# A change to a kernel

A Trainium2 kernel in raw Bass. Each change is traced through the code before it is run; then its result is given, and at the end why.

## The inputs

From the reference program:

~~~python
D_MODEL = 1024
BATCH = 1
SEQ = 1024
DEPTH = 1
DEC_BATCH = 1
DEC_SEQ = 32
PAST_LEN = 128
CHUNK = 64
Q_BLOCK = 128
T_BLOCK = 256
N_MEM = 256
EPS = 1e-6
NEG_INF = -1e30
MLA_HEADS = 8
MLA_Q_LORA = 384
MLA_KV_LORA = 256
MLA_NOPE = 64
MLA_ROPE = 32
MLA_V = 64
ROPE_THETA = 10000.0
MLA_SCALE = (MLA_NOPE + MLA_ROPE) ** -0.5
DIFF_HEADS = 8
DIFF_DH = 32
DIFF_V = 2 * DIFF_DH
DIFF_SCALE = DIFF_DH ** -0.5
MEM_HEADS = 4
MEM_DH = 128
MEM_SCALE = MEM_DH ** -0.5
PEER_HEADS = 8
PEER_NKEYS = 128
PEER_EXPERTS = PEER_NKEYS * PEER_NKEYS
PEER_DKEY = 256
PEER_HALF = PEER_DKEY // 2
PEER_TOPK = 16
BR_A = MLA_HEADS * MLA_V
BR_B = DIFF_HEADS * DIFF_V
BR_M = MEM_HEADS * MEM_DH
IN_SIZES = (MLA_Q_LORA, MLA_KV_LORA, MLA_ROPE, DIFF_HEADS * 2 * DIFF_DH, DIFF_HEADS * 2 * DIFF_DH, BR_B, BR_M)
IN_WIDTH = MLA_Q_LORA + MLA_KV_LORA + MLA_ROPE + 3 * DIFF_HEADS * 2 * DIFF_DH + BR_M
kernel_name = "streaming_hybrid_mla_diffattn_peer_step"
~~~

The reference program's inputs, by name, type and shape:

~~~text
x_prompt: float32 [1, 1024, 1024]
x_sample: float32 [1, 32, 1024]
cache_mla_ckv: float32 [1, 1, 128, 256]
cache_mla_krope: float32 [1, 1, 128, 32]
cache_diff_k: float32 [1, 1, 128, 8, 64]
cache_diff_v: float32 [1, 1, 128, 8, 64]
cache_mem_k: float32 [1, 1, 256, 4, 128]
cache_mem_v: float32 [1, 1, 256, 4, 128]
mem_prompt: float32 [1, 256, 1024]
norm_mix: float32 [1, 1024]
w_in: float32 [1, 1024, 2720]
mla_q_norm: float32 [1, 384]
w_uq: float32 [1, 384, 768]
mla_kv_norm: float32 [1, 256]
w_uk: float32 [1, 256, 512]
w_uv: float32 [1, 256, 512]
diff_lq1: float32 [1, 32]
diff_lk1: float32 [1, 32]
diff_lq2: float32 [1, 32]
diff_lk2: float32 [1, 32]
diff_subln: float32 [1, 64]
norm_mem: float32 [1, 1024]
w_mem_kv: float32 [1, 1024, 1024]
w_br_a: float32 [1, 512, 1024]
w_br_b: float32 [1, 512, 1024]
w_br_m: float32 [1, 512, 1024]
w_gate: float32 [1, 1024, 3072]
b_gate: float32 [1, 3072]
w_o: float32 [1, 1024, 1024]
norm_ffn: float32 [1, 1024]
peer_wq: float32 [1, 1024, 2048]
peer_subkeys: float32 [1, 8, 2, 128, 128]
peer_u: float32 [1, 16384, 1024]
peer_v: float32 [1, 16384, 1024]
norm_final: float32 [1024]
~~~

## The kernel

This version passes the check below. Parts that the changes do not touch are left out, as marked.

~~~python
import itertools
import math
from contextlib import ExitStack
import numpy as np
import concourse.bass as bass
from concourse import mybir
F32 = mybir.dt.float32
I32 = mybir.dt.int32
U32 = mybir.dt.uint32
ALU = mybir.AluOpType
ACT = mybir.ActivationFunctionType
AX = mybir.AxisListType.X
P = 128
D = 1024
DC = D // P
SEQ, DEC, PAST = 1024, 32, 128
TOK = SEQ + DEC
TILES = -(-TOK // P)
ROWS = TILES * P
PAD_ROWS = ROWS + 2 * P
CACHE = ROWS
KEYS = ROWS + PAST
MEM = 256
EPS = 1e-6
HEADS = 8
NOPE, ROPE, VD = 64, 32, 64
QK = NOPE + ROPE
MASKED = QK + SEQ // P
Q_LORA, KV_LORA = 384, 256
BR = 512
DDH = 32
MEM_HEADS, MDH = 4, 128
MLA_SCALE = QK ** -0.5
DIFF_SCALE = DDH ** -0.5
MEM_SCALE = MDH ** -0.5
CHUNK = 64
TOPK = 16
KEY_TILES = SEQ // P
SAMPLE = KEY_TILES
SAMPLE_KEYS = PAST + DEC
LAM_INIT = 0.8 - 0.6
PAIRS = HEADS // 2
BRANCHES = 3
QUERY = 2 * P
LOWEST = -3.0e38
HIGHEST = 3.0e38
Z_CQ, Z_KV = 0, Q_LORA
Z_DQ = Q_LORA + KV_LORA + ROPE
Z_DK, Z_DV, Z_MQ = Z_DQ + BR, Z_DQ + 2 * BR, Z_DQ + 3 * BR
HALF_BR = BR // 2
A_CHUNKS = [(Z_CQ, Q_LORA), (Z_KV, KV_LORA + ROPE)]
A_CHUNKS += [(lo + HALF_BR * i, HALF_BR) for lo in (Z_DQ, Z_MQ, Z_DK, Z_DV) for i in range(2)]
class Span:
    def __init__(self, i, tiles, place):
        self.i, self.tiles, self.nt, self.place = i, list(tiles), len(tiles), place
        self.sample = SAMPLE in tiles
        self.prompt = self.nt - self.sample
        self.rows = [min(P, TOK - t * P) for t in tiles]
        self.lo, self.n, self.width = place * P, sum(self.rows), self.nt * P
        self.keys = (max(t for t in tiles if t < SAMPLE) + 1) * P
# ... lines 61 to 67 stand in the diff
          if name != "memory" or sp.i == 0]
AT = {stage: i for i, stage in enumerate(STAGES)}
def sums(counts):
    return [sum(counts[:i]) for i in range(len(counts))]
def slope(h):
    return 2.0 ** (-8.0 * (h + 1) / HEADS)
def reach(eng, sem, value, base=0):
    if value > 0:
        eng.wait_ge(sem, base + value)
class InputsOrder:
    def __init__(self, sp):
        nt = sp.nt
        wide = [("dq", b) for b in range(4)] + [("mq", b) for b in range(4)]
        for name in ("dk", "dv"):
            for half in range(2):
                for i in range(nt):
                    wide.append((name, 2 * i + half))
        narrow = [(name, i) for i in range(nt) for name in ("lat", "ups", "heads")]
        self.units = []
        for k in range(max(len(wide), len(narrow))):
            self.units += wide[k:k + 1] + narrow[k:k + 1]
        for i in range(nt):
            self.units.insert(self.units.index(("dv", 2 * i)), ("dkturn", i))
        mm = [(name, i) for i in range(nt) for name in ("cq", "kv")]
        turn = [("h", 2 * i + j) for i in range(nt) for j in range(2)]
        for name, i in self.units:
            if name == "ups":
                mm += [(part, i) for part in ("q0", "q1", "k", "v")]
            elif name in ("dq", "mq", "dk", "dv"):
                mm.append((name, i))
            elif name == "lat":
                turn += [("cqT", i), ("kvT", i)]
            elif name == "heads":
                turn += [("kT", 2 * i), ("kT", 2 * i + 1), ("qT", 2 * i), ("qT", 2 * i + 1)]
            else:
                turn.append(("dkT", i))
        self.mm = {key: n for n, key in enumerate(mm)}
        self.turn = {key: n for n, key in enumerate(turn)}
        self.on_dve = [key[0] in ("cq", "kv") for key in mm]
        self.taken = [sum(d == self.on_dve[n] for d in self.on_dve[:n + 1]) for n in range(len(mm))]
        self.by_act = len(mm) - sum(self.on_dve)
        self.by_dve = sum(self.on_dve)
        self.turns, self.mms = len(turn), len(mm)
        self.chunk_end = []
        for c in range(len(A_CHUNKS)):
            if c < 2:
                key = (("cq", "kv")[c], nt - 1)
            else:
                name, half = ("dq", "mq", "dk", "dv")[(c - 2) // 2], (c - 2) % 2
                key = (name, 2 * half + 1) if name in ("dq", "mq") else (name, 2 * (nt - 1) + half)
            self.chunk_end.append(self.mm[key])
class AttendOrder:
    BLOCKS = 4
    def __init__(self, sp):
        self.nt, self.jobs, self.slots = sp.nt, [], []
        for g in range(PAIRS):
            for kind, heads in (("mla", 2), ("diff", 2), ("mem", 1)):
                for u in range(heads):
                    for t in sp.tiles:
                        keys = MEM if kind == "mem" else (t + 1) * P if t < KEY_TILES else SAMPLE_KEYS
                        self.jobs.append((g, kind, u, t, keys, len(self.slots)))
                        self.slots += [kind] * (2 if kind == "diff" else 1)
        self.n = len(self.jobs) // PAIRS
        self.last = {k: max(i for i, j in enumerate(self.jobs[:self.n]) if j[1] == k) for k in ("mla", "diff", "mem")}
        self.o_groups = 1
        assert sp.nt <= self.BLOCKS
        self.turn, self.o_turn, self.turns = {}, {}, 0
        for j in range(len(self.jobs) + 2):
            if j < len(self.jobs):
                self.turn[j] = self.turns
                self.turns += self.groups(j)
            if j % self.n == 1 and j > self.n:
                self.o_turn[j // self.n - 1] = self.turns
                self.turns += 3 * self.o_groups
        self.mixed = list(itertools.accumulate(int(j[1] == "diff") for j in self.jobs))
        self.shifted = list(itertools.accumulate(int(k == "diff") for k in self.slots))
        self.k_in = 48 if sp.sample else 16
        self.mems = 1 + sp.sample
    def groups(self, j):
        return -(-self.jobs[j][4] // (self.BLOCKS * P))
    def slots_of(self, j):
        return 2 if self.jobs[j][1] == "diff" else 1
# ... lines 150 to 152 left out
D_UNITS = (DC // 2) * UNITS
O_WIDTH = {"mla": VD, "diff": VD, "mem": MDH}
# ... lines 155 to 166 left out
GROUP = [(at, t, h) for at, t in enumerate(ORDER) for h in range(2 if t == SAMPLE else HEADS)]
FIRST = [next(n for n, g in enumerate(GROUP) if g[0] == at) for at in range(TILES)] + [GROUPS_ALL]
H2_LOADED = [sum(64 if t == SAMPLE else 16 for t in ORDER[at % 2:at + 1:2]) for at in range(TILES)]
PIECES = [sum(64 if t == SAMPLE else 256 for t in ORDER[:at]) for at in range(TILES + 1)]
def span_of(t):
    return next(sp for sp in SPANS if t in sp.tiles)
def tile_end(at):
    return FIRST[at + 1] * TOPK - 1 + V_LAG
class Kernel:
# ... lines 176 to 180 left out
    def memory(self):
        nc = self.nc
        self.top = 0
        def sb(ctx, name, shape, dt=F32):
            n = math.prod(shape[1:])
            self.top += n
# ... lines 187 to 194 left out
        self.q_scale = keep("q_scale", [P, PAIRS])
        self.cs = keep("cs", [P, TILES, ROPE])
        self.g_q, self.g_kv = keep("g_q", [P, Q_LORA]), keep("g_kv", [P, KV_LORA])
        self.b_gate = keep("b_gate", [P, BRANCHES, DC])
        self.g_o, self.neg_lam = keep("g_o", [P, VD]), keep("neg_lam", [P, 1])
        self.lam_sum, self.lam_exp, self.subln = keep("lam_sum", [P, 2]), keep("lam_exp", [P, 2]), keep("subln", [P, VD])
        self.A, self.C, self.D, self.E, self.F = [], [], [], [], []
        with ExitStack() as ctx:
            self.A.append(self.inputs_memory(ctx, SPANS[0], sb))
            self.lam_in, self.lam_junk = sb(ctx, "lam_in", [P, 4, DDH]), sb(ctx, "lam_junk", [P, 2, DDH])
            self.B = self.memory_memory(ctx, sb)
            self.k_mask = self.B["subT"][0:KEY_TILES, :, :].rearrange("p b n -> p (b n)")[:, 0:KEYS]
            self.q_mask = self.B["memT"][0:KEY_TILES, :, :, :].rearrange("p k c n -> p (k c n)")[:, 0:ROWS]
        self.experts_memory(keep)
        for sp in SPANS:
            above_hT = 0
            if sp.i:
                above_hT = self.top + DC * sp.width
                with ExitStack() as ctx:
                    self.A.append(self.inputs_memory(ctx, sp, sb))
            with ExitStack() as outer:
                first = sb(outer, f"DF_w{sp.i}", [P, DC, 2 * P]), sb(outer, f"DF_w_br{sp.i}", [P, 4, 2 * P])
                with ExitStack() as ctx:
                    self.pad(ctx, f"C_over_hT{sp.i}", above_hT, sb)
                    self.C.append(self.attend_memory(ctx, sp, sb))
                    above_attend = self.top
                with ExitStack() as ctx:
                    h2T = sb(ctx, f"h2T{sp.i}", [P, DC, sp.n])
                    self.F.append(self.score_memory(ctx, sp, sb, first))
                with ExitStack() as ctx:
                    fits = 2 if above_hT - self.top >= 2 * sp.n else 0
                    gate = [sb(ctx, f"D_gate{sp.i}_{k}", [P, sp.n]) for k in range(fits)]
                    self.pad(ctx, f"D_over_hT{sp.i}", above_hT, sb)
                    hT = sb(ctx, f"D_hT{sp.i}", [P, DC, sp.n]) if sp.i else None
                    mergedT = sb(ctx, f"mergedT{sp.i}", [P, DC, sp.n])
                    with ExitStack() as inner:
                        self.D.append(self.merge_memory(inner, sp, sb, first, above_attend, hT, gate))
                    with ExitStack() as inner:
                        self.E.append(self.out_memory(inner, sp, sb))
                self.D[-1]["mergedT"], self.C[-1]["oT"] = mergedT, self.D[-1]["oT"]
                self.E[-1]["h2T"] = self.F[-1]["h2T"] = h2T
        def psum(name, cols):
            return self.ctx.enter_context(nc.psum_tensor(name, [P, cols], F32))
        self.ps_s = [psum(f"scores{i}", D) for i in range(2)]
        self.ps_t, self.ps_o, self.ps_y = psum("turn", 512), psum("o", 512), psum("y_sum", D)
        self.ps_m = [self.ps_s[i // 2][:, 512 * (i % 2):512 * (i % 2 + 1)] for i in range(4)]
        self.ps_2 = [self.ps_t[:, :], self.ps_o[:, :]]
    def leave(self, n):
        self.top -= n
    def pad(self, ctx, name, top, sb):
        if top > self.top:
            sb(ctx, name, [P, top - self.top])
    def inputs_memory(self, ctx, sp, sb):
        m, i, nt = {}, sp.i, sp.nt
        m["hT"] = sb(ctx, f"A_hT{i}", [P, DC, sp.width])
        m["w_uq"] = sb(ctx, f"A_w_uq{i}", [P, Q_LORA // P, HEADS * QK])
        m["w_uk"], m["w_uv"] = (sb(ctx, f"A_w_{n}{i}", [P, KV_LORA // P, BR]) for n in ("uk", "uv"))
        m["cq"] = [sb(ctx, f"A_cq{i}_{t}", [P, Q_LORA]) for t in range(nt)]
        m["kv"] = [sb(ctx, f"A_kv{i}_{t}", [P, KV_LORA + ROPE]) for t in range(nt)]
        m["krr"] = sb(ctx, f"A_krr{i}", [P, nt, ROPE])
        m["cqT"], m["kvT"] = sb(ctx, f"A_cqT{i}", [P, Q_LORA]), sb(ctx, f"A_kvT{i}", [P, KV_LORA])
        m["v_sb"] = sb(ctx, f"A_v_sb{i}", [P, BR])
        m["row"] = [sb(ctx, f"A_row{i}_{t}", [P, BR]) for t in range(nt)]
        m["dkT"] = sb(ctx, f"A_dkT{i}", [P, 4, P])
        sb(ctx, f"A_above_scores{i}", [P, (896, 3200, 5376, 5376)[4 - nt] if i else 1])
        m["ms"], m["root"], m["rs"] = (sb(ctx, f"A_{n}{i}", [P, 3 * nt]) for n in ("ms", "root", "rs"))
        m["w_in"] = [sb(ctx, f"A_w_in{i}_{k}", [P, DC, Q_LORA if k == 0 else KV_LORA + ROPE]) for k in range(2)]
        with ExitStack() as inner:
            m["g_mix"] = sb(inner, f"A_g_mix{i}", [P, D])
            m["xt"] = [sb(inner, f"A_xt{i}_{k}", [P, D]) for k in range(2)]
            m["xn"] = [sb(inner, f"A_xn{i}_{k}", [P, D]) for k in range(2)]
        m["flat"] = [sb(ctx, f"A_flat{i}_{k}", [P, 512]) for k in range(2)]
        m["q_sb"], m["k_sb"] = sb(ctx, f"A_q_sb{i}", [P, HEADS, QK]), sb(ctx, f"A_k_sb{i}", [P, HEADS, QK])
        m["kT"], m["qT"] = sb(ctx, f"A_kT{i}", [P, HEADS, P]), sb(ctx, f"A_qT{i}", [P, HEADS, P])
        m["rot"] = sb(ctx, f"A_rot{i}", [P, 4, HEADS, ROPE // 2])
        return m
    def memory_memory(self, ctx, sb):
        m = {}
        m["w_uk"], m["w_uv"] = self.A[0]["w_uk"], self.A[0]["w_uv"]
        for name, shape in (("w_kv", [P, DC, 2 * BR]),
                            ("g_mem", [P, D]), ("cmk", [P, 2, BR]), ("cdk", [P, BR]), ("ckv", [P, KV_LORA]), ("ckr", [P, ROPE]),
# ... lines 276 to 283 stand in the diff
        kw = sp.keys + (SAMPLE_KEYS if sp.sample else 0)
        vt = sp.keys // P + (2 if sp.sample else 0)
        m["q_mla"] = [sb(ctx, f"C_q_mla{i}_{u}", [P, sp.width]) for u in range(2)]
        m["k_mla"] = [sb(ctx, f"C_k_mla{i}_{u}", [P, kw]) for u in range(2)]
        m["v_mla"] = sb(ctx, f"C_v_mla{i}", [P, vt, P])
        m["q_diff"], m["k_diff"] = sb(ctx, f"C_q_diff{i}", [P, sp.width]), sb(ctx, f"C_k_diff{i}", [P, kw])
        m["v_diff"] = sb(ctx, f"C_v_diff{i}", [P, vt, P])
        m["q_mem"] = sb(ctx, f"C_q_mem{i}", [P, sp.width])
        m["k_mem"], m["v_mem"] = sb(ctx, f"C_k_mem{i}", [P, 2, MEM]), sb(ctx, f"C_v_mem{i}", [P, 2, 2, P])
        top = max(sp.keys, MEM)
        m["probs"] = [sb(ctx, f"C_probs{i}_{k}", [P, top]) for k in range(6)]
        m["pT"] = [sb(ctx, f"C_pT{i}_{k}", [P, max(top, 2 * P)]) for k in range(2)]
        m["o"] = {k: sb(ctx, f"C_o_{k}{i}", [P, nt, P]) for k in ("mla", "diff", "mem")}
        m["o_sq"] = sb(ctx, f"C_o_sq{i}", [P, nt * 2, VD])
        m["o_ms"], m["o_root"], m["o_rs"] = (sb(ctx, f"C_{n}{i}", [P, 2 * nt]) for n in ("o_ms", "o_root", "o_rs"))
        for n in ("ntop", "sums", "inv", "coef"):
            m[n] = sb(ctx, f"C_{n}{i}", [P, 8])
        return m
    def merge_memory(self, ctx, sp, sb, first, above_attend, hT, gate):
        m, i = {}, sp.i
        m["w_gate"] = [first[0]] + [sb(ctx, f"D_w_gate{i}_{b}", [P, DC, 2 * P]) for b in range(1, BRANCHES)]
        m["w_br"] = [first[1]] + [sb(ctx, f"D_w_br{i}_{b}", [P, 4, 2 * P]) for b in range(1, BRANCHES)]
        m["gate"] = gate or [sb(ctx, f"D_gate{i}_{k}", [P, sp.n]) for k in range(2)]
        m["part"], m["acc"] = sb(ctx, f"D_part{i}", [P, sp.n]), [sb(ctx, f"D_acc{i}_{k}", [P, sp.n]) for k in range(2)]
        m["w_o_at"] = self.top
        m["w_o"] = [sb(ctx, f"DE_w_o{i}_{c}", [P, D]) for c in range(W_O_HEAD if sp.n <= W_O_EARLY else 0)]
        self.pad(ctx, f"D_below_oT{i}", above_attend, sb)
        m["oT"] = sb(ctx, f"CD_oT{i}", [P, BRANCHES * 4, sp.n])
        m["hT"] = hT or sb(ctx, f"D_hT{i}", [P, DC, sp.n])
        return m
    def out_memory(self, ctx, sp, sb):
        m, i = {}, sp.i
        head, at = self.D[i]["w_o"], self.D[i]["w_o_at"]
        m["w_o"] = head + [sb(ctx, f"E_w_o{i}_{c}", [P, D]) for c in range(len(head), DC)]
        m["g_ffn"] = sb(ctx, f"E_g_ffn{i}", [P, D])
        m["ms"], m["root"], m["rs"] = (sb(ctx, f"E_{n}{i}", [P, 2]) for n in ("ms", "root", "rs"))
        if head:
            assert self.top <= at, (self.top, at)
            self.pad(ctx, f"E_over_w_o{i}", at + len(head) * D, sb)
        for n in ("x1", "h2"):
            m[n] = [sb(ctx, f"E_{n}{i}_{k}", [P, D]) for k in range(2)]
        return m
    def score_memory(self, ctx, sp, sb, first):
        m, i = {}, sp.i
        m["w_q"] = [first[0], sb(ctx, f"F_w_q{i}_1", [P, DC, QUERY])]
        m["skT"] = [first[1][:, 0:2, 0:P], sb(ctx, f"F_skT{i}_1", [P, 2, P])]
        m["qT"] = [sb(ctx, f"F_qT{i}_{k}", [P, 2, sp.n]) for k in range(2)]
        m["sc"] = [sb(ctx, f"F_sc{i}_{k}", [P, sp.nt, QUERY]) for k in range(2)]
        return m
    def experts_memory(self, keep):
        self.u_rows = [keep(f"G_u_rows{i}", [P, D]) for i in range(SLOTS_G)]
        self.v_rows = [keep(f"G_v_rows{i}", [P, D]) for i in range(SLOTS_G)]
        self.h2 = [keep(f"G_h2_{i}", [P, D]) for i in range(2)]
        self.x1, self.g_fin = keep("G_x1", [P, D]), keep("G_g_fin", [P, D])
        self.zw = [keep(f"G_zw{i}", [P, 4 * QUADS * 32]) for i in range(2)]
        self.sc = [keep(f"G_sc{i}", [P, 2, P]) for i in range(2)]
        self.best1, self.pos1 = keep("G_best1", [P, 2, TOPK]), keep("G_pos1", [P, 2, TOPK], U32)
        self.pos1f = keep("G_pos1f", [P, 2, TOPK])
        work = keep("G_work", [P, 2 * TOPK, TOPK])
        self.cand, self.cand_rest, self.hot = work[:, 0:TOPK, :], work[:, TOPK:2 * TOPK, :], work
        self.rest = self.cand_rest.rearrange("p a b -> p (a b)").rearrange("p (j n) -> p j n", n=P)
        self.best, self.sel = keep("G_best", [P, TOPK]), keep("G_sel", [P, TOPK], U32)
        self.part, self.partf = keep("G_part", [P, 2, TOPK], U32), keep("G_partf", [P, 2, TOPK])
        self.key = keep("G_key", [P, 2, TOPK])
        self.nbest, self.esum, self.einv = keep("G_nbest", [P, 1]), keep("G_esum", [P, 1]), keep("G_einv", [P, 1])
        self.egate = keep("G_egate", [P, TOPK])
        self.idx = [keep(f"G_idx{i}", [P, BLOCK], I32) for i in range(2)]
        self.idxT = [keep(f"G_idxT{i}", [P, BLOCK], I32) for i in range(3)]
        self.gates = [keep(f"G_gates{i}", [P, TOPK]) for i in range(4)]
        self.dots = [keep(f"G_dots{i}", [P, TOPK]) for i in range(2)]
        self.gelus = [keep(f"G_gelus{i}", [P, TOPK]) for i in range(2)]
        self.weights = [keep(f"G_weights{i}", [P, BLOCK]) for i in range(2)]
        self.wT = [keep(f"G_wT{i}", [P, BLOCK]) for i in range(2)]
        self.ms, self.root, self.rs = keep("G_ms", [P, 1]), keep("G_root", [P, 1]), keep("G_rs", [P, 1])
    def semaphores(self):
        nc = self.nc
        def sem(name):
            return nc.alloc_semaphore(name=name)
        def two(name):
            return [sem(f"{name}{i}") for i in range(2)]
        self.q_scaled, self.masks_zeroed, self.masks_cut, self.masks_out = (
            sem(n) for n in ("q_scaled", "masks_zeroed", "masks_cut", "masks_out"))
        self.made, self.consts_in, self.later_in, self.opened = sem("made"), sem("consts_in"), sem("later_in"), sem("opened")
        self.pe_left, self.act_left, self.dve_left = sem("pe_left"), sem("act_left"), sem("dve_left")
        self.iota_done, self.dist_done, self.dist_cut, self.lam_summed, self.lam_exped = (
            sem(n) for n in ("iota_done", "dist_done", "dist_cut", "lam_summed", "lam_exped"))
        self.a_x, self.a_w, self.a_up, self.a_g = two("a_x"), two("a_w"), sem("a_up"), sem("a_g")
        self.a_squares, self.a_roots, self.a_normed = sem("a_squares"), sem("a_roots"), sem("a_normed")
# ... lines 372 to 384 left out
        self.c_weighed, self.c_taken = sem("c_weighed"), sem("c_taken")
# ... lines 386 to 388 left out
        self.e_w, self.e_g, self.e_x, self.e_out = [sem(f"e_w{c}") for c in range(DC)], sem("e_g"), two("e_x"), two("e_out")
# ... lines 390 to 404 left out
    def counts(self):
# ... lines 406 to 411 left out
        self.c_job0 = sums([len(o.jobs) for o in C_OF])
        self.c_mix0 = sums([o.mixed[-1] for o in C_OF])
        self.c_turn0 = sums([o.turns for o in C_OF])
        self.c_mla0 = sums([PAIRS * (16 + o.k_in) for o in C_OF])
        self.c_vmla0 = sums([PAIRS * o.k_in for o in C_OF])
        self.c_diff0 = sums([PAIRS * (16 + 2 * o.k_in) for o in C_OF])
        self.c_mem0 = sums([PAIRS * (16 + 32 * o.mems) for o in C_OF])
# ... lines 419 to 422 left out
    def ticks(self):
        out = []
        for sp in SPANS:
# ... lines 426 to 431 left out
            for j in C_OF[sp.i].jobs:
                out += [(sp.i, "attend", (0.8 if j[1] == "mem" else 1.2 if j[1] == "mla" else 1.6) + 0.0035 * j[4])] * 2
# ... lines 434 to 440 left out
        for sp in SPANS:
# ... lines 442 to 473 left out
        for sp in SPANS:
# ... lines 475 to 490 left out
    def pool(self, pool):
# ... lines 492 to 508 left out
        for u, top in ((1, P), (0, P // 2)):
            for g in range(PAIRS):
                pool.memset(self.q_scale[0:top, g:g + 1], -DIFF_SCALE / slope(2 * g + u)).then_inc(self.q_scaled, 1)
            pool.wait_ge(self.q_scaled, PAIRS * (2 - u))
# ... lines 513 to 568 left out
    def inputs_sp(self, eng, sp):
# ... lines 570 to 573 left out
        if i == 0:
# ... lines 575 to 580 left out
            eng.dma_start(self.b_gate[:, :, :], a["b_gate"].rearrange("p (b e) -> p b e", e=DC)).then_inc(self.later_in, 16)
# ... lines 582 to 598 left out
        for name, u in o.units:
# ... lines 600 to 606 left out
            elif name == "ups":
                taken(("v", u))
                eng.dma_start(s["vm"][own, :], m["v_sb"][:, :]).then_inc(self.a_v_out, 16)
            elif name == "heads":
                turned(("kT", 2 * u + 1))
                eng.dma_start(s["kT"].rearrange("c p n -> p c n")[0:QK, :, own], m["kT"][0:QK, :, :]).then_inc(self.a_k_out, 16)
# ... lines 613 to 643 left out
    def masks_stored(self, eng):
        s = self.s
        eng.wait_ge(self.masks_cut, 2 + KEY_TILES)
        for h in range(HEADS):
            eng.dma_start(s["kT"][h, QK:MASKED, :], self.k_mask).then_inc(self.masks_out, 16)
# ... lines 649 to 658 left out
    def inputs_pe(self, pe, sp):
# ... lines 660 to 664 left out
        def turn(key, blocks, top):
# ... lines 666 to 668 left out
            for b, src in enumerate(blocks):
                last = pe.transpose(self.ps_2[n % 2][0:top, b * P:(b + 1) * P], src, ident[:, :])
# ... lines 671 to 686 left out
        def tokens(t):
            return [m["hT"][:, c, t * P:(t + 1) * P] for c in range(DC)]
        def columns(c, lo, n):
            return [m["w_in"][c % 2][:, k, lo:lo + n] for k in range(DC)]
# ... lines 691 to 707 left out
        for name, u in o.units:
# ... lines 709 to 719 left out
            elif name == "heads":
                pe.wait_ge(self.a_heads, self.nt0[i] + u + 1)
                for key, buf in (("kT", m["k_sb"]), ("qT", m["q_sb"])):
                    for j in range(2):
                        turn((key, 2 * u + j), [buf[:, 4 * j + b, :] for b in range(4)], QK)
            elif name in ("dq", "mq"):
# ... lines 726 to 729 left out
                product((name, u), columns(c, lo, P), [m["hT"][:, k, :] for k in range(DC)])
# ... lines 731 to 742 left out
    def inputs_act(self, act, sp):
# ... lines 744 to 749 left out
        def copy(key, dst, width, top):
            n = o.turn[key]
            act.wait_ge(self.a_turned, self.a_turn0[i] + n + 1)
            src = self.ps_2[n % 2][0:top, 0:width]
# ... lines 754 to 773 left out
        for name, u in o.units:
# ... lines 775 to 777 left out
            elif name == "ups":
# ... lines 779 to 781 left out
                take(("k", u), m["k_sb"][:, :, 0:NOPE], BR)
                if u:
                    act.wait_ge(self.a_v_out, 16 * (done0 + u))
                take(("v", u), m["v_sb"][:, :], BR)
            elif name == "heads":
                for key, out in (("kT", self.a_k_out), ("qT", self.a_q_out)):
# ... lines 788 to 791 left out
            elif name in ("dq", "mq"):
# ... lines 793 to 795 left out
                if name == "dq" and i == 0 and u == 0:
                    act.wait_ge(self.q_scaled, 2 * PAIRS)
# ... lines 798 to 905 left out
    def memory_loads(self, eng):
        m, a = self.B, self.a
        two = "(m p) n -> p m n"
        eng.dma_start(m["mem"][:, :, :], a["mem_prompt"].rearrange(two, p=P)).then_inc(self.b_mem, 16)
# ... lines 910 to 916 left out
    def memory_sp(self, eng, sp):
# ... lines 918 to 925 left out
        eng.dma_start(s["vm"][cache, :], m["v_sb"][:, :]).then_inc(self.b_stored, 16)
        eng.wait_ge(self.b_turn_out, 14)
        eng.dma_start(s["kT"].rearrange("c p n -> p c n")[0:QK, :, cache], m["kT"][0:QK, :, :]).then_inc(self.b_stored, 16)
        eng.wait_ge(self.b_mm_out, 6)
        eng.dma_start(s["mk"].rearrange(two, p=P), m["mk"][:, :, :]).then_inc(self.b_stored, 16)
        eng.dma_start(s["mv"].rearrange(two, p=P), m["mv"][:, :, :]).then_inc(self.b_stored, 16)
# ... lines 932 to 936 left out
    def memory_pe(self, pe, sp):
# ... lines 938 to 940 left out
        def turn(blocks, top=P):
# ... lines 942 to 944 left out
            for b, src in enumerate(blocks):
                last = pe.transpose(self.ps_2[n % 2][0:top, b * P:(b + 1) * P], src, ident[:, :])
            last.then_inc(self.b_turned, 1)
            count["turn"] += 1
        def product(lhs, w, lo):
# ... lines 950 to 952 left out
            for c in range(len(lhs)):
                last = pe.matmul(self.ps_m[n % 4], lhs[c], w[:, c, lo:lo + BR], start=(c == 0), stop=(c == len(lhs) - 1))
# ... lines 955 to 975 left out
        for k in range(2):
            pe.wait_ge(self.b_turn_out, 10 + 2 * k)
            for j in range(2):
                product([m["memT"][:, k, c, :] for c in range(DC)], m["w_kv"], j * BR)
        for k in range(2):
            pe.wait_ge(self.b_mm_out, 3 + 2 * k)
            turn([m["mk"][:, k, h * P:(h + 1) * P] for h in range(4)])
        pe.drain().then_inc(self.pe_left, 1)
        yield
    def memory_act(self, act, sp):
# ... lines 986 to 992 left out
        def copy(dst, width, top=P):
            n = count[0]
            act.wait_ge(self.b_turned, n + 1)
            src = self.ps_2[n % 2][0:top, 0:width]
# ... lines 997 to 1007 left out
            for j in range(2):
                copy(m["memT"][:, k, 4 * j:4 * j + 4, :], 512)
        for j in range(2):
            copy(m["kT"][0:QK, 4 * j:4 * j + 4, :], 512, QK)
        for k in range(2):
            copy(m["mkT"][:, :, k * P:(k + 1) * P], 512)
        act.drain().then_inc(self.act_left, 1)
        yield
    def memory_dve(self, dve, sp):
        m = self.B
        self.enter(dve, 0, "memory")
        dve.wait_ge(self.b_mem, 32)
        for k in range(2):
            dve.tensor_tensor_reduce(out=m["mn"][:, k, :], in0=m["mem"][:, k, :], in1=m["mem"][:, k, :], scale=1.0 / D, scalar=EPS,
                                     op0=ALU.mult, op1=ALU.add, accum_out=m["ms"][:, k:k + 1])
        dve.drain().then_inc(self.b_squares, 1)
        dve.wait_ge(self.lam_exped, 1)
        dve.tensor_scalar(self.neg_lam[:, :], self.lam_exp[:, 1:2], self.lam_exp[:, 0:1], -LAM_INIT, ALU.subtract, ALU.add)
        dve.wait_ge(self.b_roots, 1)
        dve.reciprocal(m["rs"][:, :], m["root"][:, :])
        dve.drain()
        for k in range(2):
            dve.scalar_tensor_tensor(out=m["mn"][:, k, :], in0=m["mem"][:, k, :], scalar=m["rs"][:, k:k + 1], in1=m["g_mem"][:, :],
                                     op0=ALU.mult, op1=ALU.mult).then_inc(self.b_normed, 1)
        dve.wait_ge(self.b_mm, 1)
        dve.tensor_copy(m["k_sb"][:, :, 0:NOPE], self.ps_m[0].rearrange("p (h d) -> p h d", d=NOPE)).then_inc(self.b_mm_out, 1)
        dve.wait_ge(self.b_small, 64)
        dve.tensor_copy(m["k_sb"][:, :, NOPE:], m["ckr"][:, :].unsqueeze(1).to_broadcast([P, HEADS, ROPE]))
        dve.drain().then_inc(self.b_keys, 1)
        for n, dst in enumerate((m["v_sb"][:, :], m["mk"][:, 0, :], m["mv"][:, 0, :], m["mk"][:, 1, :], m["mv"][:, 1, :])):
            dve.wait_ge(self.b_mm, n + 2)
            dve.tensor_copy(dst, self.ps_m[(n + 1) % 4]).then_inc(self.b_mm_out, 1)
        dve.drain().then_inc(self.dve_left, 1)
        yield
    def banks(self, sp):
        if sp.i:
            return [self.ps_t[:, :]], [self.ps_o[:, :]]
        return [self.ps_t[:, :], self.ps_y[:, 0:512]], [self.ps_o[:, :], self.ps_y[:, 512:D]]
    def load_keys(self, eng, sp, buf, top, src, c, signal):
        parts = [(0, 0, sp.keys)] + [(sp.keys, CACHE, PAST), (sp.keys + PAST, SEQ, DEC)] * sp.sample
        for lo, src_lo, n in parts:
            eng.dma_start(buf[0:top, lo:lo + n], src[c, :, src_lo:src_lo + n]).then_inc(signal, 16)
    def load_values(self, eng, sp, buf, rows, cache, g, signal):
        cols = slice(g * P, (g + 1) * P)
        eng.dma_start(buf[:, 0:sp.keys // P, :], rows[0:sp.keys, :].rearrange("(t p) n -> p t n", p=P)[:, :, cols]).then_inc(signal, 16)
        if sp.sample:
            eng.dma_start(buf[:, sp.keys // P, :], cache[:, cols]).then_inc(signal, 16)
            eng.dma_start(buf[0:DEC, sp.keys // P + 1, :], rows[SEQ:TOK, cols]).then_inc(signal, 16)
    def load_mla(self, eng, sp, g, u):
        m, s = self.C[sp.i], self.s
        eng.dma_start(m["q_mla"][u][0:MASKED, :], s["qT"][2 * g + u, :, sp.cols]).then_inc(self.c_mla[u], 16)
        self.load_keys(eng, sp, m["k_mla"][u], MASKED, s["kT"], 2 * g + u, self.c_mla[u])
    def attend_sp(self, eng, sp):
        m, o, a, s, i = self.C[sp.i], C_OF[sp.i], self.a, self.s, sp.i
        self.open_stage(eng, i, "attend")
        def scored(g, u):
            j = g * o.n + u * o.nt + o.nt - 1
            eng.wait_ge(self.c_scored, self.c_slot0[i] + o.jobs[j][5] + 1)
        for g in range(PAIRS):
            done = self.c_job0[i] + (g - 1) * o.n
            for u in range(2):
                if g:
                    scored(g - 1, u)
                if g or i == 0:
                    self.load_mla(eng, sp, g, u)
            if g:
                eng.wait_ge(self.c_weighed, done + o.last["mla"] + 1)
            if g or i == 0:
                self.load_values(eng, sp, m["v_mla"], s["vm"], s["vm"][CACHE:CACHE + PAST, :], g, self.c_vmla)
            if g:
                eng.wait_ge(self.c_weighed, done + o.last["diff"] + 1)
            eng.dma_start(m["q_diff"][:, :], s["dqT"][g, :, sp.cols]).then_inc(self.c_diff, 16)
            self.load_keys(eng, sp, m["k_diff"], P, s["dkT"], g, self.c_diff)
            self.load_values(eng, sp, m["v_diff"], s["dv"], a["cache_diff_v"], g, self.c_diff)
            if g:
                eng.wait_ge(self.c_weighed, done + o.last["mem"] + 1)
            eng.dma_start(m["q_mem"][:, :], s["mqT"][g, :, sp.cols]).then_inc(self.c_mem, 16)
            for k, v in enumerate((s["mv"], a["cache_mem_v"])[0:o.mems]):
                eng.dma_start(m["k_mem"][:, k, :], s["mkT"][k, g, :, :]).then_inc(self.c_mem, 16)
                eng.dma_start(m["v_mem"][:, k, :, :], v.rearrange("(t p) n -> p t n", p=P)[:, :, g * P:(g + 1) * P]).then_inc(self.c_mem, 16)
            for _ in range(2 * o.n):
                yield
        self.load_merge(eng, sp, 0, 0)
        eng.wait_ge(self.c_weighed, self.c_job0[i] + (PAIRS - 1) * o.n + o.last["mla"] + 1)
        eng.dma_start(self.D[i]["hT"][:, :, :], s["hT"].rearrange("c p n -> p c n")[:, :, sp.lo:sp.lo + sp.n]).then_inc(self.d_h, 16)
        yield
        yield
    def attend_pe(self, pe, sp):
        m, o, i, nt = self.C[sp.i], C_OF[sp.i], sp.i, sp.nt
        ident, jobs = self.ident, o.jobs
        ps_t, ps_o = self.banks(sp)
        banks, outs = len(ps_t), len(ps_o)
        self.enter(pe, i, "attend")
        def free_slot(at):
            at -= 2
            if at < 0:
                return
            if o.slots[at] == "diff":
                pe.wait_ge(self.c_shifted, 2 * self.c_mix0[i] + o.shifted[at])
            else:
                pe.wait_ge(self.c_exped, self.c_slot0[i] + at + 1)
        def scores(j):
            g, kind, u, t, keys, slot = jobs[j]
            if t == sp.tiles[0]:
                if kind == "mla":
                    pe.wait_ge(self.c_mla[u], self.c_mla0[i] + (g + 1) * (16 + o.k_in))
                elif kind == "diff":
                    pe.wait_ge(self.c_diff, self.c_diff0[i] + (g + 1) * (16 + 2 * o.k_in))
                else:
                    pe.wait_ge(self.c_mem, self.c_mem0[i] + (g + 1) * (16 + 32 * o.mems))
            q = slice(sp.tiles.index(t) * P, (sp.tiles.index(t) + 1) * P)
            lo = 0 if t < SAMPLE else sp.keys
            for k in range(o.slots_of(j)):
                free_slot(slot + k)
            for c in range(0, keys, 512):
                n = min(512, keys - c)
                for k in range(o.slots_of(j)):
                    if kind == "mla":
                        lhs, rhs = m["q_mla"][u][0:MASKED, q], m["k_mla"][u][0:MASKED, lo + c:lo + c + n]
                    elif kind == "diff":
                        part = slice(DDH * (2 * u + k), DDH * (2 * u + k + 1))
                        lhs, rhs = m["q_diff"][part, q], m["k_diff"][part, lo + c:lo + c + n]
                    else:
                        lhs, rhs = m["q_mem"][:, q], m["k_mem"][:, int(t == SAMPLE), :]
                    last = pe.matmul(self.ps_s[(slot + k) % 2][:, c:c + n], lhs, rhs, start=True, stop=True)
                    if c + n == keys:
                        last.then_inc(self.c_scored, 1)
        def bank_free(n):
            reach(pe, self.c_turn_out, n - banks + 1, self.c_turn0[i])
        def turn(j, n):
            _, kind, _, _, keys, slot = jobs[j]
            if n == 0:
                if kind == "diff":
                    pe.wait_ge(self.c_mixed, self.c_mix0[i] + o.mixed[j])
                else:
                    pe.wait_ge(self.c_exped, self.c_slot0[i] + slot + 1)
            probs, at, c = m["probs"][slot % 6], o.turn[j] + n, o.BLOCKS * P * n
            bank_free(at)
            for b in range(c, min(keys, c + o.BLOCKS * P), P):
                w = min(P, keys - b)
                last = pe.transpose(ps_t[at % banks][0:w, b - c:b - c + P], probs[:, b:b + w], ident[:, :])
            last.then_inc(self.c_turned, 1)
        def weigh(j):
            g, kind, u, t, keys, _ = jobs[j]
            if j % o.n == 0:
                pe.wait_ge(self.c_vmla, self.c_vmla0[i] + (g + 1) * o.k_in)
            pe.wait_ge(self.c_turn_out, self.c_turn0[i] + o.turn[j] + o.groups(j))
            reach(pe, self.c_taken, j - outs + 1, self.c_job0[i])
            blocks = -(-keys // P)
            for b in range(blocks):
                w = min(P, keys - b * P)
                if kind == "mem":
                    v = m["v_mem"][:, int(t == SAMPLE), b, :]
                else:
                    tile = b if t < SAMPLE else sp.keys // P + b
                    v = m["v_" + kind][0:w, tile, VD * u:VD * (u + 1)]
                last = pe.matmul(ps_o[j % outs][:, 0:O_WIDTH[kind]], m["pT"][j % 2][0:w, b * P:(b + 1) * P], v,
                                 start=(b == 0), stop=(b == blocks - 1))
            last.then_inc(self.c_weighed, 1)
        def turn_o(g):
            at = o.o_turn[g]
            for kind in ("mla", "diff", "mem"):
                if kind == "diff":
                    pe.wait_ge(self.c_normed, PAIRS * i + g + 1)
                else:
                    pe.wait_ge(self.c_taken, self.c_job0[i] + g * o.n + o.last[kind] + 1)
                for c in range(o.o_groups):
# ... lines 1175 to 1195 left out
        turn_o(PAIRS - 1)
        pe.drain().then_inc(self.pe_left, 1)
    def attend_act(self, act, sp):
# ... lines 1199 to 1203 left out
        def exp(j):
            _, kind, _, _, keys, slot = jobs[j]
            act.wait_ge(self.c_maxed, self.c_job0[i] + j + 1)
            for k in range(o.slots_of(j)):
                col, at = 2 * (j % 4) + k, slot + k
                probs = m["probs"][at % 6]
                src = probs if kind == "diff" else self.ps_s[at % 2]
                act.activation(probs[:, 0:keys], src[:, 0:keys], ACT.Exp, bias=m["ntop"][:, col:col + 1],
                               scale=-1.0 if kind == "diff" else 1.0,
                               accum_out=m["sums"][:, col:col + 1]).then_inc(self.c_exped, 1)
        def copy(j):
            keys = jobs[j][4]
            if j >= 2:
                act.wait_ge(self.c_weighed, self.c_job0[i] + j - 1)
# ... lines 1218 to 1227 left out
        def take_o(j):
# ... lines 1229 to 1231 left out
            act.wait_ge(self.c_weighed, self.c_job0[i] + j + 1)
            act.wait_ge(self.c_inverse, self.c_job0[i] + j + 1)
            col, lo, w = 2 * (j % 4), 0 if kind == "mem" else VD * u, O_WIDTH[kind]
            act.activation(m["o"][kind][:, sp.tiles.index(t), lo:lo + w], ps_o[j % outs][:, 0:w], ACT.Copy,
                           scale=m["inv"][:, col:col + 1]).then_inc(self.c_taken, 1)
        def copy_o(g):
            at = o.o_turn[g]
            for n, kind in enumerate(("mla", "diff", "mem")):
                act.wait_ge(self.c_turned, self.c_turn0[i] + at + n + 1)
                act.activation(m["oT"][:, g + PAIRS * n, :], ps_t[(at + n) % banks][:, 0:sp.n], ACT.Copy).then_inc(self.c_turn_out, 1)
        exp(0)
        exp(1)
        for j in range(len(jobs) + 1):
# ... lines 1245 to 1251 left out
            k = j - o.last["diff"] - 2
            if k >= 0 and k % o.n == 0:
                act.wait_ge(self.c_squares, PAIRS * i + k // o.n + 1)
# ... lines 1255 to 1259 left out
        copy_o(PAIRS - 1)
        act.drain().then_inc(self.act_left, 1)
    def attend_dve(self, dve, sp):
# ... lines 1263 to 1265 left out
        def maximum(j):
# ... lines 1267 to 1269 left out
            if kind == "diff":
# ... lines 1271 to 1280 left out
        def mix(j):
# ... lines 1282 to 1285 left out
            if kind != "diff":
# ... lines 1287 to 1294 left out
        heads_view = m["o"]["diff"][:, :, :].rearrange("p t (u v) -> p (t u) v", v=VD)
        o_sq, o_rs = m["o_sq"], m["o_rs"]
        def square_o(g):
            dve.wait_ge(self.c_taken, self.c_job0[i] + g * o.n + o.last["diff"] + 1)
# ... lines 1299 to 1303 left out
        def norm_o(g):
            dve.wait_ge(self.c_roots, PAIRS * i + g + 1)
# ... lines 1306 to 1314 left out
        for j in range(len(jobs) + 1):
            if j + 1 < len(jobs):
                mix(j + 1)
            k = j - o.last["diff"] - 2
# ... lines 1319 to 1326 left out
        if o.last["diff"] + 2 == o.n:
            norm_o(PAIRS - 1)
        dve.drain().then_inc(self.dve_left, 1)
    def merge_sp(self, eng, sp):
        m, i = self.D[sp.i], sp.i
        self.open_stage(eng, i, "merge")
        for g in range(DC // 2):
# ... lines 1334 to 1348 left out
    def merge_pe(self, pe, sp):
        m, i, n = self.D[sp.i], sp.i, sp.n
        pe.wait_ge(self.d_h, 16 * (i + 1))
        for unit in range(D_UNITS):
# ... lines 1353 to 1356 left out
            if par == 0:
                pe.wait_ge(self.d_w[b], 32 * (DC // 2 * i + g + 1))
# ... lines 1359 to 1361 left out
            for c in range(DC):
                pe.matmul(gates[:, 0:n], m["w_gate"][b][:, c, block], m["hT"][:, c, :], start=(c == 0), stop=(c == DC - 1))
# ... lines 1364 to 1403 left out
    def out_sp(self, eng, sp):
        m, a, s, i, nt = self.E[sp.i], self.a, self.s, sp.i, sp.nt
        self.open_stage(eng, i, "out")
        self.load_w_o(eng, m, range(len(self.D[i]["w_o"]), DC))
# ... lines 1408 to 1426 left out
    def out_pe(self, pe, sp):
# ... lines 1428 to 1430 left out
        def project(t):
# ... lines 1432 to 1434 left out
            for c in range(DC):
                if t == 0:
                    pe.wait_ge(self.e_w[c], 16 * (i + 1))
                for half in range(2):
                    last = pe.matmul(self.ps_s[t % 2][0:r, 512 * half:512 * half + 512], mergedT[:, c, t * P:t * P + r],
                                     m["w_o"][c][:, 512 * half:512 * half + 512], start=(c == 0), stop=(c == DC - 1))
# ... lines 1441 to 1522 left out
    def score_pe(self, pe, sp):
        m, i, nt, n = self.F[sp.i], sp.i, sp.nt, sp.n
        pe.wait_ge(self.e_turn_out, 2 * (self.nt0[i] + nt))
        for h in range(HEADS):
            w, skT, qT = m["w_q"][h % 2], m["skT"][h % 2], m["qT"][h % 2]
            pe.wait_ge(self.f_w[h % 2], 32 * (HEADS // 2 * i + h // 2 + 1))
            for j in range(2):
# ... lines 1530 to 1532 left out
                for c in range(DC):
                    last = pe.matmul(self.ps_m[k % 2][:, 0:n], w[:, c, j * P:(j + 1) * P], m["h2T"][:, c, :],
                                     start=(c == 0), stop=(c == DC - 1))
# ... lines 1536 to 1704 left out
    def rows_of(self, t):
        if t == SAMPLE:
            return [(32 * c, 8 * c) for c in range(4)]
        return [(32 * c + 8 * q, 32 * q + 8 * c) for c in range(4) for q in range(4)]
    def load_scores(self, act, m):
        _, t, h = GROUP[m]
        sp = span_of(t)
        per = 16 * (1 + sp.sample)
        last = 4 * h + 3 if t == SAMPLE else h
        act.wait_ge(self.f_out[last % 2], self.f_out0[sp.i] + per * (last // 2 + 1))
        if t == SAMPLE:
# ... lines 1716 to 1720 left out
        sp = span_of(t)
        k = sp.tiles.index(t)
        act.wait_ge(self.e_out[k % 2], self.e_out0[k % 2][sp.i] + 32 * (k // 2 + 1))
    def load_h2(self, act, at):
# ... lines 1725 to 1729 left out
        if t == SAMPLE:
# ... lines 1731 to 1749 left out
    def spread(self, act, b):
        z, first = self.zw[b % 2], 4 if GROUP[2 * b][1] == SAMPLE else 0
# ... lines 1752 to 1826 left out
def build(nc, a, outs):
    s = dict(outs)
    for name, shape in (("hT", (DC, P, ROWS)), ("vm", (KEYS, BR)), ("kT", (HEADS, MASKED, KEYS)), ("qT", (HEADS, MASKED, ROWS)),
# ... lines 1830 to 1862 left out
def kernel(**inputs):
# ... lines 1864 to 1888 left out
    outs = {name: nc.dram_tensor(f"out_{name}", shape, F32, kind="ExternalOutput").ap() for name, shape in
            (("y", (P + TOK, D)), ("ckv", (ROWS, KV_LORA)), ("krope", (ROWS, ROPE)), ("dk", (ROWS, BR)), ("dv", (ROWS, BR)),
             ("mk", (MEM, BR)), ("mv", (MEM, BR)))}
# ... lines 1892 to 1896 left out
    return (rows("y", P, P + SEQ, 1, SEQ, D), rows("y", P + SEQ, P + TOK, 1, DEC, D),
            rows("ckv", 0, SEQ, *prompt, KV_LORA), rows("krope", 0, SEQ, *prompt, ROPE),
            rows("dk", 0, SEQ, *prompt, HEADS, VD), rows("dv", 0, SEQ, *prompt, HEADS, VD),
            rows("mk", 0, MEM, 1, 1, MEM, MEM_HEADS, MDH), rows("mv", 0, MEM, 1, 1, MEM, MEM_HEADS, MDH),
            rows("ckv", SEQ, TOK, *sample, KV_LORA), rows("krope", SEQ, TOK, *sample, ROPE),
            rows("dk", SEQ, TOK, *sample, HEADS, VD), rows("dv", SEQ, TOK, *sample, HEADS, VD))
~~~

## The check

Each version is built for the chip and then run in the instruction-level simulator with its race detector on. The run must end, and the outputs must be finite and agree with the reference within bounds. A version can fail by a data race, a semaphore race, a deadlock, NaN or inf, wrong values, a read of memory that it has not written, or a refusal by the build. The simulator fills memory that was never written with NaN and refuses most reads of bytes that still belong to an earlier tile. The race detector takes semaphore waits and drains, with what follows from them, as order. Queue order serves between TensorE's matmuls and transposes, except in the row-tile case below; on another engine it does not order a compute instruction's write after an earlier compute instruction's read, whatever the distance. It also counts as data races, when nothing orders them, two engines on one PSUM bank and 32-partition quadrant, reads included; two matmuls from different row tiles of one tiling mode into one bank and quadrant; and two Pool instructions in which different Q7 cores both read or both write the same 16 partitions, the cores being counted from each operand's start partition. A wait on an engine's compute instruction covers its earlier compute instructions. Most reads of SBUF or PSUM bytes last written under another tensor's name are refused, padding included.

## Change 1, to the kernel above

~~~diff
--- before.py
+++ after.py
@@ -61,7 +61,7 @@
         self.cols = slice(self.lo, self.lo + self.width)
     def own(self, k):
         return slice(self.tiles[k] * P, (self.tiles[k] + 1) * P)
-RUNS = ((0, 1), (2, 3, 4, SAMPLE), (5, 6, 7))
+RUNS = ((0, 1, SAMPLE), (2, 3, 4), (5, 6, 7))
 SPANS = [Span(i, run, sum(len(r) for r in RUNS[:i])) for i, run in enumerate(RUNS)]
 ORDER = [t for run in RUNS for t in run]
 STAGES = [(sp.i, name) for sp in SPANS for name in ("inputs", "memory", "attend", "merge", "out", "score")
@@ -276,8 +276,9 @@
                             ("sub", [P, 2 * HEADS, P]), ("mem", [P, 2, D]), ("mn", [P, 2, D]), ("ms", [P, 2]), ("root", [P, 2]),
                             ("rs", [P, 2]), ("memT", [P, 2, DC, P]), ("ckvT", [P, KV_LORA]), ("cmkT", [P, MEM_HEADS, MEM]),
                             ("mkT", [P, MEM_HEADS, MEM]), ("cdkT", [P, 4, P]), ("subT", [P, 2 * HEADS, P]), ("k_sb", [P, HEADS, QK]),
-                            ("v_sb", [P, BR]), ("kT", [P, HEADS, P]), ("mk", [P, 2, BR]), ("mv", [P, 2, BR])):
+                            ("v_sb", [P, BR]), ("kT", [P, HEADS, P])):
             m[name] = sb(ctx, f"B_{name}", shape)
+        m["mk"], m["mv"] = m["mem"][:, :, 0:BR], m["mem"][:, :, BR:D]
         return m
     def attend_memory(self, ctx, sp, sb):
         m, i, nt = {}, sp.i, sp.nt
~~~

### Trace

1. Hunk 1 alters `RUNS`: SAMPLE (tile 8) moves from span 1 to span 0. It touches `SPANS`, `ORDER`, per-span shapes and semaphore bases. Hunk 2 drops tensors `B_mk` and `B_mv`; `m["mk"]` and `m["mv"]` become column halves of `B_mem`.

2. Span numbers. Span 0: tiles 0, 1, 8, nt 3, n = 288, width 384, lo 0, keys 256. Span 1: tiles 2 to 4, n = 384, lo 384, keys 640. Span 2: lo 768, unchanged. The places sum to 9 tiles, which is ROWS. `max(t for t in tiles if t < SAMPLE)` is defined in each span.

3. Does the B alias overwrite live data? `mem` is DMA-written (`b_mem`, 32), read by DVE in the square pass, which a drain closes, and then read by `scalar_tensor_tensor(... in0=m["mem"][:, k, :]`. The first new write is `mk[:, 0, :]`, on DVE, after `wait_ge(self.b_mm, 3)`. Queue order does not order that write after the read, so a semaphore chain or an explicit drain is needed.

4. Follow the chain. The reading instruction itself does `then_inc(self.b_normed, 1)`. Its output `mn` goes through the PE transposes and ACT's copy into `memT`; PE then waits `b_turn_out` at 10 + 2k before multiplying `memT[:, k]`. Products 1 and 2 are uk and uv, 3 and 4 are k = 0 (mk, mv), 5 and 6 are k = 1. The DVE loop waits 2, 3, 4, 5, 6 for v_sb, mk0, mv0, mk1, mv1. The transpose's own wait is left out, but it must cover its read of `mn`, and the same increment covers the read of `mem`. Block k is overwritten only after the first product of block k, so no read of `mem[:, 1]` is pending when `mk1` or `mv1` is written.

5. Are mk and mv disjoint, legal and same-named? Columns 0:512 and 512:1024 of each block are disjoint. Both halves stay within tensor `B_mem`, so no foreign name appears. Partitions still come from dim 0, and later dims step inside the row, as the Trainium skill's SBUF page requires. PE transposes of `mk[:, k]` wait `b_mm_out` 3 + 2k, exactly after mk0 (3) and mk1 (5); the stores wait 6. This closes.

6. Space of the first phase, in floats. A[0] at nt 3: 3072 + 2304 + 2048 + 1152 + 864 + 96 + 640 + 512 + 1536 + 512 + 1 + 27 + 5376 + 5120 = 23260, against 21011 at nt 2. B falls from 28454 to 26406. With lam 192, the total goes from 49657 to 49858: growth of 804 bytes. Printed keeps add 1089, giving 50947 of about 53248 usable, before the left-out keeps. Not all keeps are printed, so the margin cannot be formed exactly; the growth is small.

7. Later phases. The largest old D region was span 1 at n = 416. Span 0's D without `w_o` head is 3072 + 2304 + 7584 + 3456 + 2304 = 18720; span 1 at 384 has span 2's sizes. A[1] uses table index 4 − 3, giving 3200, as span 2 does. If a head exists, `assert self.top <= at` gains room in span 0, because `at` grows with n. `W_O_EARLY` itself is left out.

8. Attend in span 0. Two banks now meet nt 3: 15 jobs per pair, last diff 11, 11 + 2 < 15, so `norm_o` falls within the loop. Job 2 (sample, 160 keys) uses bank 0, block 1 with w = 32; `weigh` reads `pT` rows `0:w` only. `reach(pe, self.c_taken, j - outs + 1` guards `ps_o`. `probs` width 256 holds 160 keys. `copy_o` takes 288 columns, under 512.

9. Counts and sources. `k_in` = 48 and `mems` = 2 now apply in span 0: `load_keys` issues 3 DMAs, `load_values` 3, matching 16 + 48 and 16 + 96; mem issues 1 + 4 DMAs, 80 = 16 + 64. Bases come from `sums`. Are cache rows in `kT`, `vm`, `dkT`, `mkT[1]` stored by then? They are stored in span 0's memory stage, before attend; span 0 already needed `mkT[0]` and `mv` from it. The end of `memory_sp` is left out, so the full `b_stored` wait is not visible.

10. Experts. `ORDER`, `FIRST`, `PIECES`, `H2_LOADED` all derive from `RUNS`. SAMPLE's groups become 16 and 17, so `GROUP[2 * b]` at b = 8 still pairs both. Waits on `e_out` use `k % 2` with k = 2 now, through computed bases. Mask construction by place is left out.

11. Weighing: no printed line fails. The riskiest new access is the DVE write of `mk`/`mv` over `mem`, closed by `b_normed` → transpose → `b_turn_out` 10 + 2k → `b_mm`. The residual risk is the unseen mask lines, cache-store waits and space margin. A pass is forecast.

Verdict before the run: it passes the check (chance of passing: 75 in 100).

### Result

The version read memory that it had not written, or went out of bounds.

~~~text
RuntimeError: Attempt to read data for sbuf tensor C_q_diff1 (id: 247) accessed memory that's potentially conflicting with
  - D_hT1 (line 188, 
~~~

## Trying a fix

The message, cut after `D_hT1 (line 188,`, says that a read of `C_q_diff1` met bytes of `D_hT1`. `attend_sp` loads `D[i]["hT"]` once the last pair's last mla job is weighed, while diff jobs still have to read `q_diff`. So the load may cover only `q_mla`, `k_mla` and `v_mla`. In span 1 `first` takes 3072 floats and `above_hT` is also 3072 above the base, so `D_hT1` and `C_q_mla1_0` start together. The mla buffers now take 768 + 1280 + 640 = 2688; `D_hT1` takes 8 * 384 = 3072 and covers all 384 columns of `q_diff`. Before hunk 1's `RUNS` line it was 3520 against 3328. Span 2 has 3840 against 3072; span 0 puts `hT` above attend. A floor under `q_diff` mends this and keeps the early load, which a later wait would delay.

~~~diff
--- before.py
+++ after.py
@@ -285,7 +285,9 @@
         kw = sp.keys + (SAMPLE_KEYS if sp.sample else 0)
         vt = sp.keys // P + (2 if sp.sample else 0)
+        hT_end = self.top + DC * sp.n if i else 0
         m["q_mla"] = [sb(ctx, f"C_q_mla{i}_{u}", [P, sp.width]) for u in range(2)]
         m["k_mla"] = [sb(ctx, f"C_k_mla{i}_{u}", [P, kw]) for u in range(2)]
         m["v_mla"] = sb(ctx, f"C_v_mla{i}", [P, vt, P])
+        self.pad(ctx, f"C_above_D_hT{i}", hT_end, sb)
         m["q_diff"], m["k_diff"] = sb(ctx, f"C_q_diff{i}", [P, sp.width]), sb(ctx, f"C_k_diff{i}", [P, kw])
         m["v_diff"] = sb(ctx, f"C_v_diff{i}", [P, vt, P])
~~~

The pad adds 384 floats in span 1 only, so `q_diff` starts where `D_hT1` ends; the mla addresses stay. Attend then reaches about 15922 floats above its base, under the 17280 (more with a `w_o` head) below `oT` in merge, so neither `oT` nor the peak moves. The early load still waits for every reader below it. The risk is a second fault further on, in the experts' left-out lines, where SAMPLE now stands third in `ORDER`. Chance of passing: 72 in 100.

The patched version passed the check.

The run bears out the floor under `q_diff`; the counts in the forecast rest on the printed shapes. The second fault it feared, a guess at left-out lines, did not show; the patched version was not run on a chip. The patch cures the fault by place: it adds no wait and keeps both hunks of the change, for 384 floats of unused space in span 1. Spans 0 and 2 keep their layout, and by the printed shapes neither has this overlap.

## Why change 1 failed

The checker's rule decides: most reads of bytes last written under another tensor's name are refused, a score matmul's among them. Jobs 6 to 11 of the last pair are diff, and nothing orders their remaining score matmuls before the hT load, which waits for job 5. Until the change the MLA buffers alone covered hT, so that wait sufficed. A chip would be harmed too, by the code's addresses: hT data can replace the queries before they are read (not run).

The trace in hindsight. Step 7 went too far: "span 1 at 384 has span 2's sizes" holds for the merge tensors sized by `n`, not for attend. Width and `n` match, but `kw` and `vt` follow `sp.keys`, 640 in span 1 and 1024 in span 2. Step 7 summed D for space and never asked which attend buffers lie under `D_hT`. Its "The largest old D region was span 1" also left out the `D_below_oT` pad up to `above_attend`.

Step 8 traced attend in span 0 only, where the hand-over was safe. The load with `o.last["mla"] + 1` in `attend_sp` was visited by no step. That line, read with `D_over_hT`, `C_over_hT` and the order of buffers in `attend_memory`, shows the overlap before a run. Removing SAMPLE from span 1 shrinks hT by 256 floats, but it also drops 320 floats of `k_mla`, 256 of `v_mla` and 256 of `q_mla`. Step 11's "no printed line fails" was therefore false, and the risk did not lie in the unseen lines it named: the patched version passed with those lines as they stand.

To carry over. When a change, of tile grouping or otherwise, alters buffer sizes or places, recompute for every span which old buffers an early load overlays, and check that the load's wait covers the last reader of each of them.
